# A change to a kernel

A Trainium2 kernel in Tile. Each change is traced through the code before it is run; then its result is given, and at the end why.

## The inputs

From the reference program:

~~~python
D_MODEL = 1024
BATCH = 1
SEQ = 2048
DEPTH = 1
HEAD_DIM = 64
A_HEADS = 6
A_WIDTH = A_HEADS * HEAD_DIM
DILATED_PATTERNS = ((128, 1), (512, 4), (2048, 16))
B_HEADS = 6
B_NOPE = 64
B_ROPE = 32
B_VDIM = 64
Q_RANK = 192
KV_RANK = 128
B_WIDTH = B_HEADS * B_VDIM
ROPE_THETA = 10000.0
QBLOCK = 128
C_GROUPS = 4
C_GROUP_DIM = 64
C_WIDTH = C_GROUPS * C_GROUP_DIM
CHUNK = 128
MIX_WIDTH = A_WIDTH + B_WIDTH + C_WIDTH
D_FF = 4 * D_MODEL
ALPHA = (2 * DEPTH) ** 0.25
BETA = (8 * DEPTH) ** -0.25
EPS = 1e-5
NEG_INF = -1e30
OFF_CQ = 3 * A_WIDTH
OFF_CKV = OFF_CQ + Q_RANK
OFF_KPE = OFF_CKV + KV_RANK
OFF_U = OFF_KPE + B_ROPE
OFF_V = OFF_U + C_WIDTH
P_IN = OFF_V + C_WIDTH
kernel_name = 'hybrid_dilated_mla_sgu_deepnorm_encoder'
_first_inputs = setup_inputs
_narrow_inputs = setup_inputs
~~~

The reference program's inputs, by name, type and shape:

~~~text
x: float32 [1, 2048, 1024]
w_in: float32 [1, 1024, 2016]
q_norm: float32 [1, 192]
w_q_up: float32 [1, 192, 576]
kv_norm: float32 [1, 128]
w_kv_up: float32 [1, 128, 768]
sgu_ln_g: float32 [1, 256]
sgu_ln_b: float32 [1, 256]
sgu_w: float32 [1, 4, 128, 128]
sgu_b: float32 [1, 4, 128]
mix_norm: float32 [1, 1024]
w_out: float32 [1, 1024, 1024]
ln1_g: float32 [1, 1024]
ln1_b: float32 [1, 1024]
w_ff1: float32 [1, 1024, 4096]
b_ff1: float32 [1, 4096]
w_ff2: float32 [1, 4096, 1024]
b_ff2: float32 [1, 1024]
ln2_g: float32 [1, 1024]
ln2_b: float32 [1, 1024]
~~~

## The kernel

This version passes the check below. Parts that the changes do not touch are left out, as marked.

~~~python
import math
import contextlib
from contextlib import ExitStack
import numpy as np
import concourse.bass as bass
import concourse.tile as tile
from concourse import mybir
from concourse._compat import with_exitstack
from concourse.masks import make_identity
F32 = mybir.dt.float32
F32R = mybir.dt.float32r
BF16 = mybir.dt.bfloat16
AF = mybir.ActivationFunctionType
ALU = mybir.AluOpType
AX = mybir.AxisListType
PSUM = bass.MemoryType.PSUM
DRAM = bass.MemoryType.DRAM
S = 2048
DM = 1024
DFF = 4096
P = 128
NH = 6
HD = 64
EPS = 1e-5
ALPHA = 2.0 ** 0.25
TB = 512
NB = S // TB
NT = S // P
KD = DM // P
SLOPES = [float(np.float32(2.0 ** (-8.0 * (i + 1) / NH))) for i in range(NH)]
DILS = (1, 4, 16)
BIG = 1e30
OFFX = 60
RB = 3
ME = 3
LLAG = 4
LATE_ROWS = 2
U_STEP = 1
U_LAST = 2
N_LAST = 3
M_STEP = 2
XR = 4
W_CUT = (0, 256, 512, 1024)
G_GAP = 5
G_STEP = 3
X_BUFS = 9
RATE_P = 2.1
RATE_D = 0.75
RATE_O = 2.8
D_WAIT = 14
D_LAG = 2
D_GAP = 0
D_PREP = 0
D_MAX = 3
D_MRATE = 2.2
MP = 4
ON_POOL = "qks"
ALAG = 0
HP_L = 0
HP_PG = 50
HP_PW = 0
HP_PE = 0
HP_LS = 20
HP_LE = 0
HP_LP = 0
HP_LM = 50
HP_LA = 0
HP_LV = 0
HP_LF = 0
HP_LQ = 100
HP_LK = 100
HP_DM = -100
HP_DR = 0
HP_DS = 0
HP_DT = 0
HP_DE = 0
HP_DV = 100
HP_DC = 0
M0_LAG = 3
HP = dict(L=HP_L, PG=HP_PG, PW=HP_PW, PE=HP_PE, LS=HP_LS, LE=HP_LE, LP=HP_LP, LM=HP_LM, LA=HP_LA, LV=HP_LV, LF=HP_LF, LQ=HP_LQ, LK=HP_LK, DM=HP_DM, DR=HP_DR, DS=HP_DS, DT=HP_DT, DE=HP_DE, DV=HP_DV, DC=HP_DC)
MS_C = None
MS_M = None
MS_F = None
QB = 3
SSB = "av"
PTB = ("av", "st")
PT_AV = 1920
X_EARLY = 5
Q_TO = 18
def f(ap):
    return ap.bitcast(F32)
@with_exitstack
def hybrid_layer(ctx: ExitStack, tc: tile.TileContext, a):
    nc = tc.nc
    act, dve, pool, pe, sp = nc.scalar, nc.vector, nc.gpsimd, nc.tensor, nc.sync
    def sbuf(es, name, side="left", bufs=1):
        return es.enter_context(tc.tile_pool(name=name, bufs=bufs, side=side, reuse_waits="tile"))
    cpool = sbuf(ctx, "const")
    sm = sbuf(ctx, "small", bufs=2)
    dpool = ctx.enter_context(tc.tile_pool(name="scratch", bufs=1, space=DRAM))
    ppool = ctx.enter_context(tc.tile_pool(name="psum", bufs=1, space=PSUM))
    BANKS = dict(st=3, mx=3, av=1, ac=1)
    def bank(kind, nm, shape=(P, TB)):
        return ppool.tile(list(shape), F32, tag=kind, name=nm, bufs=BANKS[kind])
    ident = cpool.tile([P, P], F32, name="ident")
    make_identity(nc, ident)
    ones = cpool.tile([P, 2], F32, name="ones")
    pool.memset(ones, 1.0)
    mhalf = cpool.tile([P, 16], F32, name="mhalf")
    pool.memset(mhalf, -0.5)
    dt_ = lambda shape, nm: dpool.tile(shape, F32, name=nm)
# ... lines 112 to 121 left out
    x1T_d = [dt_([P, KD, S // 2], f"x1T_d{i}") for i in range(2)]
    xb_d = [dt_([TB, DM], f"xb_d{i}") for i in range(NB)]
    xx_d = [dt_([P, 14, TB], f"xx_d{i}") for i in range(KD // 2)]
    vv_d = [[dt_([P, 14, TB], f"vv_d{c}{i}") for i in range(2)] for c in range(DFF // TB)]
    hid_d = [[dt_([P, 4, TB], f"hid_d{i}_{j}") for j in range(NB)] for i in range(8)]
    def hp(k):
        return tc.high_priority(HP[k]) if HP.get(k) else contextlib.nullcontext()
    def dma(out, in_):
        sp.dma_start(f(out) if out.dtype == F32R else out, f(in_) if in_.dtype == F32R else in_)
    def put(out, in_):
        act.dma_start(f(out) if out.dtype == F32R else out, f(in_) if in_.dtype == F32R else in_)
    def mm3(ps, wh, wl, xh, xl, first, last, reopen=False):
        pe.matmul(ps, wh, xh, start=first, stop=False, skip_group_check=reopen)
        pe.matmul(ps, wl, xh, start=False, stop=False, skip_group_check=reopen)
        pe.matmul(ps, wh, xl, start=False, stop=last, skip_group_check=reopen)
    def rstd(sp_pool, out, var, n, scale, tag):
        t = sp_pool.tile([P, 16], F32, tag=tag, name=tag)
        dve.tensor_scalar(t[:, :n], var, scale, EPS, ALU.mult, ALU.add)
        pool.tensor_tensor(out, t[:, :n], mhalf[:, :n], op=ALU.pow)
    def bcast(ap, n=P):
        return ap.to_broadcast([n, ap.shape[-1]])
    def spread(ps, cols):
        for j in range(cols.shape[-1]):
            pe.transpose(ps[:, j * P:(j + 1) * P], cols[:, j:j + 1].to_broadcast([P, P]), ident)
    def load_x(pl, b, eng, bufs, raw, nr, wait=()):
        xs = []
        for k in range(KD):
            if k < len(wait):
                wait[k]()
            xr = raw.tile([P, TB], F32, tag="xr", name=f"xr{b}_{k}", bufs=nr)
            dma(xr, a["xT"][:, k, b * TB:(b + 1) * TB])
            xh = pl.tile([P, TB], F32R, tag="xh", name=f"xh{b}_{k}", bufs=bufs)
            xl = pl.tile([P, TB], F32R, tag="xl", name=f"xl{b}_{k}", bufs=bufs)
# ... lines 155 to 158 left out
    def load_wf(pl, nm, src, tag, bufs, w=1024, two=False, raw=None):
        wr = (raw or pl).tile([P, 1024], F32, tag="wfr", name=f"wfr{nm}", bufs=2)
        if two:
            dma(wr[0:64, :w], src)
            dma(wr[64:128, :w], src)
        else:
            dma(wr[:, :w], src)
        wh = pl.tile([P, w], F32R, tag=f"{tag}h", name=f"{tag}h{nm}", bufs=bufs)
        wl = pl.tile([P, w], F32R, tag=f"{tag}l", name=f"{tag}l{nm}", bufs=bufs)
        act.copy(wh, wr[:, :w])
        dve.tensor_tensor(wl, wr[:, :w], f(wh), op=ALU.subtract)
        return wh, wl
    def latent_columns(xp):
        with ExitStack() as es:
# ... lines 173 to 176 left out
            def acc_bank(nm):
                count[0] += 1
                return bank(("st", "mx")[count[0] % 2], nm)
            gains = up.tile([P, 3], F32, name="gains")
            rr = {}
            def columns(b, xs, ws):
                craw = op.tile([P, 3, TB], F32, tag="craw", name=f"craw{b}")
                ssq = bank("av", f"ssq{b}", (P, 2, 4))
                sq = []
                for i in range(3):
# ... lines 187 to 191 left out
                    q = op.tile([P, TB], F32, tag="sq", name=f"sq{i}_{b}", bufs=3)
# ... lines 193 to 199 left out
                r = op.tile([P, 2, 4], F32, tag="rr", name=f"rr{b}")
# ... lines 201 to 204 left out
            def norm(b, craw):
                cn = [op.tile([P, 3, TB], F32R, tag=f"cn{x}", name=f"cn{x}{b}", bufs=1) for x in "hl"]
                for g, tiles in ((0, (0, 1)), (1, (2,))):
                    rb = acc_bank(f"rb{b}{g}")
                    spread(rb, rr[b][:, g])
                    for i in tiles:
                        h = cn[0][:, i]
                        cr = craw[:, i]
                        if i == 1:
                            cr = op.tile([P, TB], F32, tag="c1", name=f"c1{b}")
# ... lines 215 to 223 left out
            def spill(src, dst, nm):
                st = op.tile([P, TB], F32, tag="st", name=f"sp{nm}", bufs=4)
                act.copy(st, src)
                put(dst, st)
            def rotate(pe_, sw, rows, tb, dst, nm, cs):
                t1 = op.tile([P, TB], F32, tag="st", name=f"rt1{nm}", bufs=4)
                t2 = op.tile([P, TB], F32, tag="st", name=f"rt2{nm}", bufs=4)
                dve.tensor_tensor(t1[:rows], pe_, cs[0][:rows], op=ALU.mult)
                dve.tensor_tensor(t2[:rows], sw, cs[1][:rows], op=ALU.mult)
                dve.tensor_tensor(t1[:rows], t1[:rows], t2[:rows], op=ALU.add)
                dma(dst[0:rows, tb], t1[:rows])
            def up_project(b, craw, cn, ws):
                w0, w1, w2 = ws
                tb = slice(b * TB, (b + 1) * TB)
                cs = [op.tile([P, TB], F32, tag=f"tb{x}", name=f"tb{x}{b}") for x in "cs"]
                for x in range(2):
                    dma(cs[x], a["cs"][x][:, tb])
                kr = op.tile([P, TB], F32, tag="st", name=f"kr{b}", bufs=4)
                dve.tensor_copy(kr[0:32], craw[64:96, 1])
                ks = op.tile([P, TB], F32, tag="st", name=f"ks{b}", bufs=4)
# ... lines 244 to 267 left out
                for t in range(4):
# ... lines 269 to 271 left out
                    st = op.tile([P, TB], F32, tag="st", name=f"spv{b}_{t}", bufs=4)
# ... lines 273 to 275 left out
            def gating_columns(b, xs, t):
                tk = slice(t * P, (t + 1) * P)
                ps = acc_bank(f"psg{t}_{b}")
                for k in range(KD):
                    wh, wl = wg[k // 2]
                    kc = slice((k % 2) * 512, (k % 2) * 512 + 512)
                    mm3(ps, xs[k][0][:, tk], xs[k][1][:, tk], wh[:, kc], wl[:, kc], k == 0, k == KD - 1)
                    if k % 4 == 3:
                        yield
                u = op.tile([P, 512], F32, tag="gu", name=f"gu{t}_{b}")
                act.activation(u, ps, AF.Gelu_apprx_tanh)
                put(uv_d[b][:, t], u)
            raw = wp.tile([P, 1024], F32, tag="wfr", name="wfrc0", bufs=2)
            ws = [tuple(wp.tile([P, 1024], F32R, tag=f"wc{x}", name=f"wc{x}c0", bufs=7) for x in "hl")]
            def piece(i, j):
                dma(raw[:, i:j], a["wf"][0][:, i:j])
                act.copy(ws[0][0][:, i:j], raw[:, i:j])
                dve.tensor_tensor(ws[0][1][:, i:j], raw[:, i:j], f(ws[0][0][:, i:j]), op=ALU.subtract)
            first = [lambda i=i, j=j: piece(i, j) for i, j in zip(W_CUT, W_CUT[1:])]
            craw, uw, wg, work = {}, None, [], []
            def step(n=1):
                for _ in range(n):
                    if work and next(work[0], 1) == 1:
                        work.pop(0)
# ... lines 300 to 326 left out
    def projection(es, xp, xs):
        with es:
# ... lines 329 to 331 left out
            wsh = up.tile([P, 4, P], F32R, name="wsh")
            wsl = up.tile([P, 4, P], F32R, name="wsl")
            lng = up.tile([P, 256], F32, name="lng")
            lnb = up.tile([P, 256], F32, name="lnb")
            bs = up.tile([P, 4], F32, name="bs")
            def consts():
                dma(lng, bcast(a["sgu_g"]))
                dma(lnb, bcast(a["sgu_lb"]))
                dma(bs, a["sgu_bT"])
                wsr = op.tile([P, 4, P], F32, tag="st", name="wsr")
                dma(wsr, a["sguT"])
                act.copy(wsh, wsr)
                pool.tensor_tensor(wsl, wsr, f(wsh), op=ALU.subtract)
            def gate(b, UV):
                U, V = UV[:, :, 0:256], UV[:, :, 256:512]
                mv = op.tile([P, 4, 2], F32, tag="mv", name=f"mv{b}")
                for j in range(4):
                    bst = op.tile([P, 6], F32, tag="bst", name=f"bst{b}_{j}")
# ... lines 350 to 352 left out
                rv = op.tile([P, 4], F32, tag="rv", name=f"rv{b}")
                rstd(op, rv, mv[:, :, 1], 4, 1.0, "rst")
                vh = up.tile([P, 4, 256], F32R, tag="vh", name=f"vh{b}")
# ... lines 356 to 360 left out
                for q in range(2):
                    vl = up.tile([P, 4, P], F32R, tag="vl", name=f"vl{b}_{q}")
# ... lines 363 to 372 left out
                sc = op.tile([P, 4], F32, tag="sc", name=f"sc{b}")
                for j in range(4):
                    jk = op.tile([P, 256], F32, tag="jk", name=f"jk{b}_{j}", bufs=1)
                    act.activation(jk, U[:, j], AF.Square, accum_out=sc[:, j:j + 1])
                rc = op.tile([P, 4], F32, tag="rc", name=f"rc{b}")
# ... lines 378 to 382 left out
                for ft in range(2):
# ... lines 384 to 386 left out
                    st = op.tile([P, TB], F32, tag="st", name=f"sty{b}_{ft}")
# ... lines 388 to 390 left out
            def gates():
                for b in range(NB):
                    UV = up.tile([P, 4, 512], F32, tag="UV", name=f"UV{b}")
                    dma(UV, uv_d[b])
                    for _ in range(G_GAP):
                        yield
                    yield from gate(b, UV)
            def load_w(nm, src):
                w = src.shape[-1]
                wr = wp.tile([P, 768], F32, tag="wr", name=f"wr{nm}")
                dma(wr[:, :w], src)
                h = wp.tile([P, 768], F32R, tag="wh", name=f"wh{nm}", bufs=4)
                l = wp.tile([P, 768], F32R, tag="wl", name=f"wl{nm}", bufs=4)
                with hp("PW"):
                    act.copy(h[:, :w], wr[:, :w])
                    dve.tensor_tensor(l[:, :w], wr[:, :w], f(h[:, :w]), op=ALU.subtract)
                return h, l
            side = [gates()]
            def step_side():
                while side:
                    with hp("PG"):
                        if next(side[0], 1) == 1:
                            side.pop(0)
                        else:
                            return
            for b in (NB - 1, *range(NB - 1)):
# ... lines 417 to 419 left out
                for i in range(6):
# ... lines 421 to 433 left out
                    sh = op.tile([P, TB], F32R, tag="sh", name=f"sh{i}_{b}")
                    sl = op.tile([P, TB], F32R, tag="sl", name=f"sl{i}_{b}")
# ... lines 436 to 442 left out
                for t in range(4):
# ... lines 444 to 452 left out
                    va = op.tile([P, TB], F32, tag="st", name=f"va{b}_{t}")[:, :384]
# ... lines 454 to 459 left out
    def latent(done):
        SC = 96.0 ** -0.5
        LAG = LLAG
# ... lines 463 to 469 left out
        K = [[sets[i].tile([97, S], F32R, name=f"K{x}{i}") for x in "HL"] for i in range(2)]
        VV = {}
        vraw = {}
        def split_k(t, rows, raw, c):
            with hp("LK"):
                act.copy(t[0][rows, c], raw[rows])
                (pool if "k" in ON_POOL else dve).tensor_tensor(t[1][rows, c], raw[rows], f(t[0][rows, c]), op=ALU.subtract)
        def load_k(h, b):
            tb = slice(b * TB, (b + 1) * TB)
            raw = qp.tile([96, TB], F32, tag="raw", name=f"kr{h}_{b}", bufs=2)
            dma(raw[0:64], kn_d[h // 2][(h % 2) * 64:(h % 2) * 64 + 64, tb])
            rows = slice(0, 64)
            if h < 2:
                dma(raw[64:96], kp_d[:, tb])
                rows = slice(0, 96)
                if b == 0:
                    pool.memset(f(K[h][0][96:97]), 1.0)
            return lambda: split_k(K[h % 2], rows, raw, tb)
        def load_v(h, c):
            if c == 0:
                VV[h] = sets[h % 2].tile([P, NT, P], F32R, tag="VV", name=f"VV{h}")
            raw = qp.tile([P, 8, 64], F32, tag="vraw", name=f"vraw{h}_{c}", bufs=1)
            t = slice(8 * c, 8 * c + 8)
            dma(raw, vb_d[h // 2][:, t, (h % 2) * 64:(h % 2) * 64 + 64])
            def split():
                act.copy(VV[h][:, t, 0:64], raw)
                pool.tensor_tensor(VV[h][:, t, 64:128], raw, f(VV[h][:, t, 0:64]), op=ALU.subtract)
            return split
        def load_q(h, b):
            tb = slice(b * TB, (b + 1) * TB)
            s = dict(h=h, b=b)
            raw = qp.tile([96, TB], F32, tag="raw", name=f"qr{h}_{b}", bufs=2)
            dma(raw[0:64], qn_d[h // 2][(h % 2) * 64:(h % 2) * 64 + 64, tb])
            dma(raw[64:96], qp_d[h // 4][(h % 4) * 32:(h % 4) * 32 + 32, tb])
            for x in "HL":
                s["Q" + x] = qp.tile([97, TB], F32R, tag=f"Q{x}", name=f"Q{x}{h}_{b}")
            def split():
                with hp("LQ"):
                    act.copy(s["QH"][0:96], raw)
                    (pool if "q" in ON_POOL else dve).tensor_tensor(s["QL"][0:96], raw, f(s["QH"][0:96]), op=ALU.subtract)
            s["split"] = split
            s["m16"] = qp.tile([P, 4, 4], F32, tag="m16", name=f"m16{h}_{b}")
            s["c"] = 0
            return s
        def max_to(s, lim):
            kh = K[s["h"] % 2][0]
            while s["c"] < lim:
# ... lines 517 to 523 left out
                if c == 15:
                    m4 = qp.tile([P, 4], F32, tag="m4", name=f"m4{s['h']}_{s['b']}")
# ... lines 526 to 530 left out
        def score(s, kt):
# ... lines 532 to 540 left out
            pr = ep.tile([P, TB], F32, tag="pr", name=f"pr{nm}", bufs=MP)
            ph = ep.tile([P, TB], F32R, tag="ph", name=f"ph{nm}")
            pl = ep.tile([P, TB], F32R, tag="pl", name=f"pl{nm}")
# ... lines 544 to 553 left out
        def add_up(s, kt, pr):
            if kt == 0:
                s["pr"] = pr
                return
            old = s["pr"] if kt == 1 else s["ac"]
            if kt == 1:
                s["ac"] = bank("ac", f"acp{s['h']}_{s['b']}")
            if kt == NT - 1:
                s["ac"] = fp.tile([P, TB], F32, tag="ac", name=f"ac{s['h']}_{s['b']}", bufs=2)
            with hp("LA"):
                dve.tensor_tensor(s["ac"], old, pr, op=ALU.add)
        def value(s, kt, ph, pl):
            h, b = s["h"], s["b"]
            if kt == 0:
                s["av"] = bank("av", f"av{h}_{b}")
            with hp("LV"):
                pe.matmul(s["av"], VV[h][:, kt], ph, start=(kt == 0), stop=False)
                pe.matmul(s["av"], VV[h][:, kt], pl, start=False, stop=(kt == NT - 1))
            if kt == NT - 1:
                while sums and sums[0][0] is s:
                    add_up(*sums.pop(0))
                finish(s)
        due = []
        def finish(s):
            h, b = s["h"], s["b"]
            nm = f"{h}_{b}"
            y = fp.tile([64, TB], F32, tag="y", name=f"y{nm}", bufs=2)
# ... lines 581 to 583 left out
            rc = fp.tile([P, 4], F32, tag="rc", name=f"rc{nm}")
            def den():
                dn = bank("mx", f"dn{nm}", (P, 4))
                for j in range(4):
                    pe.matmul(dn[:, j:j + 1], s["ac"][:, j * P:(j + 1) * P], ones[:, 0:1], start=True, stop=True)
                dve.reciprocal(rc, dn)
            def store():
                rb = bank("mx", f"rb{nm}")
                spread(rb, rc)
                dve.tensor_tensor(y, y, rb[0:64], op=ALU.mult)
                r0 = (h % 2) * 64
                dma(y_d[3 + h // 2][b][r0:r0 + 64], y)
                done.add((h, b))
            due.append([2, den])
            due.append([4, store])
        def tick():
            for e in due:
                e[0] -= 1
            while due and due[0][0] <= 0:
                due.pop(0)[1]()
# ... lines 604 to 666 left out
    def dilated():
# ... lines 668 to 671 left out
        dp = es.enter_context(tc.tile_pool(name="ad", bufs=2, space=DRAM))
        D = fp.tile([P, 256], F32, name="D")
        dma(D, a["dist"])
        KB = fp.tile([65, S], F32R, name="KB")
        pool.memset(f(KB[64:65]), 1.0)
        def prep(h):
# ... lines 678 to 680 left out
            QA = qp.tile([P, S], F32R, tag="QA", name=f"QA{h}")
            QB = qp.tile([65, S], F32R, tag="QB", name=f"QB{h}")
            KA = qp.tile([P, S], F32R, tag="KA", name=f"KA{h}")
            s.update(QA=QA, QB=QB, KA=KA, KB=KB, V=[], bias=[])
            def load(c):
                cs_ = slice(c * 1024, (c + 1) * 1024)
                dma(QA[0:64, cs_], qa_d[hp][0][rows, cs_])
                dma(KA[0:64, cs_], ka_d[hp][0][rows, cs_])
                dma(QA[64:128, cs_], qa_d[hp][0][rows, cs_])
                dma(KA[64:128, cs_], ka_d[hp][1][rows, cs_])
                dma(QB[0:64, cs_], qa_d[hp][1][rows, cs_])
            s["parts"] = [lambda: load(0), lambda: load(1)]
            def rest():
                for p, d in enumerate(DILS):
                    bt = qp.tile([P, 256], F32, tag=f"bias{p}", name=f"bias{h}_{p}")
                    act.activation(bt, D, AF.Copy, scale=-8.0 * SLOPES[h] * d)
                    s["bias"].append(bt)
            s["parts"].insert(0, rest)
            def values(p):
                d = DILS[p]
                v = qp.tile([P, d, NT // d, 66], F32, tag=f"v{p}", name=f"v{h}_{p}", bufs=1)
                src = va_d[:, h * HD:(h + 1) * HD].rearrange("(n p r) c -> p r n c", r=d, p=P)
                pool.memset(v[:, :, :, 64:65], 1.0)
                for r in range(d if d == 4 else 1):
                    if d == 16:
                        dma(v[:, :, 0, 0:64], src[:, :, 0])
                    else:
                        dma(v[:, r, :, 0:64], src[:, r])
                s["V"].append(v.rearrange("p r n c -> p (r n) c")[:, :, 0:65])
            s["values"] = values
            s["mc"] = [qp.tile([P, 16], F32, tag=f"mc{p}", name=f"mc{h}_{p}") for p in range(3)]
            s["u"] = 0
            return s
        def tok(ap, d, r, i0, n):
            if d == 1:
                return ap[:, i0:i0 + n]
            return ap[:, r + i0 * d:r + (i0 + n - 1) * d + 1:d]
        def wide(p, tl, j):
            r, n, w0, w, o = tl[j]
            pitch = TB // len(tl)
            if p == 2:
                return 0, P, (j * pitch, j * pitch + (2 * P if j < len(tl) - 1 else P))
            return min(w0, S // DILS[p] - 256), 256, (j * pitch, j * pitch + 256)
        def cols(ap, p, tl, j):
            r, n, w0, w, o = tl[j]
            m0, m, (c0, c1) = wide(p, tl, j)
            if p == 2 and c1 - c0 > P:
                return ap.rearrange("p (i r) -> p r i", r=16)[:, r:r + 2, :]
            return tok(ap, DILS[p], r, m0, m)
        def bank_cols(ps, p, tl, j):
            m0, m, (c0, c1) = wide(p, tl, j)
            out = ps[:, c0:c1]
            return out.rearrange("p (r i) -> p r i", i=P) if p == 2 and c1 - c0 > P else out
        def at(p, tl, j):
            return wide(p, tl, j)[2][0] + tl[j][2] - wide(p, tl, j)[0]
        def tiles(p):
            d = DILS[p]
            L = S // d
            out = []
            for r in range(d):
                for n in range(L // P):
                    w0, w1 = max(0, n * P - 64), min(L, n * P + 192)
                    out.append((r, n, w0, w1 - w0, w0 - (n * P - 64)))
            return out
# ... lines 745 to 750 left out
        NU = len(units)
        NU0 = sum(u[0] == 0 for u in units)
        def max_to(s, lim):
            while s["u"] < lim:
# ... lines 755 to 758 left out
                with hp("DM"):
# ... lines 760 to 762 left out
                    for j, (r, n, w0, w, o) in enumerate(tl):
                        col = {0: n, 1: n * 4 + r, 2: r}[p]
                        jk = ep.tile([P, 256], BF16, tag="jk", name=f"jk{s['h']}_{u}_{j}", bufs=1)
# ... lines 766 to 772 left out
        def first_max(s):
            h = s["h"]
            md = s["md"] = dp.tile([3, S], F32, tag="md", name=f"md{h}")
            ps = bank("mx", f"amt{h}")
            mt = qp.tile([16, P], F32, tag="mt", name=f"amt{h}s", bufs=1)
            pe.transpose(ps[0:16, 0:P], s["mc"][0], ident)
            act.copy(mt, ps[0:16, 0:P])
            dma(md[0:1].rearrange("o (n p) -> (o n) p", p=P), mt)
        def max_done(s):
# ... lines 782 to 784 left out
            m3 = qp.tile([P, 3, 16], F32, tag="m3", name=f"m3{h}")
            dma(m3, md.rearrange("t (p r) -> p t r", p=P))
            mm = qp.tile([P, 16], F32R, tag="mm", name=f"mm{h}")
            def row():
                with hp("DR"):
                    dve.tensor_reduce(mm, m3.rearrange("p t r -> p r t"), AX.X, ALU.max, negate=True)
                    mr = dp.tile([1, S], F32, tag="mr", name=f"amr{h}")
                    dma(mr.rearrange("o (p r) -> (o p) r", p=P), f(mm))
                    dma(f(s["QB"][64:65, :]), mr)
            due.append([2, row])
        due = []
        def tick():
            for e in due:
                e[0] -= 1
            while due and due[0][0] <= 0:
                due.pop(0)[1]()
# ... lines 801 to 819 left out
        first, last = {}, {}
# ... lines 821 to 823 left out
        def score(s, u):
# ... lines 825 to 834 left out
            tt = ep.tile([P, TB], F32, tag="tt", name=f"tt{nm}", bufs=2)
            pr = ep.tile([P, TB], F32, tag="pr", name=f"apr{nm}", bufs=D_LAG + 1)
# ... lines 837 to 891 left out
        def finish(s):
            h, acc = s["h"], s["acc"]
            dd = dp.tile([1, S], F32, tag="dd", name=f"dd{h}")
            dma(dd, acc[64:65, :])
            dc = fp.tile([P, 16], F32, tag="dc", name=f"dc{h}")
            dma(dc, dd.rearrange("o (p r) -> (o p) r", p=P))
            rc = fp.tile([P, 16], F32, tag="rc", name=f"arc{h}")
            rd = dp.tile([1, S], F32, tag="rd", name=f"ard{h}")
            def inv():
                dve.reciprocal(rc, dc)
                dma(rd.rearrange("o (p r) -> (o p) r", p=P), rc)
            def store(q):
                rb = ep.tile([64, TB], F32, tag="rb", name=f"arb{h}_{q}", bufs=RB)
                qs = slice(q * TB, (q + 1) * TB)
                dma(rb, bcast(rd[:, qs], 64))
                (pool if "s" in ON_POOL else dve).tensor_tensor(acc[0:64, qs], acc[0:64, qs], rb, op=ALU.mult)
                r0 = (h % 2) * 64
                dma(y_d[h // 2][q][r0:r0 + 64], acc[0:64, qs])
# ... lines 910 to 922 left out
        for h in range(NH):
# ... lines 924 to 930 left out
            cur["acc"] = fp.tile([65, S], F32, tag="acc", name=f"acc{h}", bufs=2)
# ... lines 932 to 959 left out
    def mixers(first):
        stg = a.get("stages", "cpldof")
        done = set()
        A = latent(done) if "l" in stg else None
# ... lines 964 to 977 left out
        def loop():
            nonlocal A, early, acc
            while A is not None or fillers:
# ... lines 981 to 983 left out
                with hp("L"):
                    if A is not None and next(A, 1) == 1:
                        A = None
# ... lines 987 to 996 left out
        def rest():
            for _ in ffn or ():
                pass
        sched(MS_F, rest)
    def layer_norm(t, sums, g, b, nm, junk, store, eng, stats=None, mul=None):
        nm_ = sm.tile([P, 1], F32, tag="lm", name=f"lm{nm}", bufs=4)
        vs = sm.tile([P, 2], F32, tag="lv", name=f"lv{nm}", bufs=4)
        r = sm.tile([P, 1], F32, tag="lr", name=f"lr{nm}", bufs=4)
        nr = sm.tile([P, 1], F32, tag="ln", name=f"ln{nm}", bufs=4)
        def mean():
            if stats is not None:
                dve.bn_aggr(vs, stats)
                dve.tensor_scalar(nm_, vs[:, 0:1], -1.0, 0.0, ALU.mult, ALU.add)
                return
            dve.tensor_scalar(nm_, sums[:, 0:1], sums[:, 1:2], -1.0 / DM, ALU.add, ALU.mult)
            for n in range(2):
                act.activation(junk(f"lj{nm}{n}"), t[n], AF.Square, bias=nm_, accum_out=vs[:, n:n + 1])
        def scale():
            if stats is not None:
                rstd(sm, r, vs[:, 1:2], 1, 1.0, "lrs")
            else:
                v = sm.tile([P, 1], F32, tag="lw", name=f"lw{nm}")
                dve.tensor_tensor(v, vs[:, 0:1], vs[:, 1:2], op=ALU.add)
                rstd(sm, r, v, 1, 1.0 / DM, "lrs")
            dve.tensor_tensor(nr, nm_, r, op=ALU.mult)
        def apply():
            dve.scalar_tensor_tensor(t[0], t[0], nm_, g[0], ALU.add, ALU.mult)
            act.activation(t[1], t[1], AF.Identity, bias=nr, scale=r)
            dve.scalar_tensor_tensor(t[0], t[0], r, b[0], ALU.mult, ALU.add)
            (mul or pool).tensor_tensor(t[1], t[1], g[1], op=ALU.mult)
            eng.tensor_tensor(t[1], t[1], b[1], op=ALU.add)
            store()
        return [mean, scale, apply]
    def out_projection(done):
        OB = 256
# ... lines 1032 to 1040 left out
        mix = rp.tile([P, 8], F32, name="mix")
        dma(mix, a["mixT"])
        def page(pl, tag, nm, bufs, dt=F32, w=TB):
            return pl.tile([P, w], dt, tag=tag, name=nm, bufs=bufs)
        def ht(nm):
            return page(hp, "ht", nm, 8)
        def rows(src, nm):
            out = []
            for n in range(2):
                t = rp.tile([P, TB], F32, name=f"{nm}{n}")
                dma(t, bcast(src[:, n * TB:(n + 1) * TB]))
                out.append(t)
            return out
        wo = {}
        def load_w(k, n):
            wr = ht(f"wor{k}_{n}")
            dma(wr, a["w_out"][k * P:(k + 1) * P, n * TB:(n + 1) * TB])
            h, l = page(wp, "wo", f"woh{k}_{n}", 32, F32R), page(wp, "wo", f"wol{k}_{n}", 32, F32R)
            def split():
                act.activation(h, wr, AF.Copy, scale=mix[:, k:k + 1])
                dve.scalar_tensor_tensor(l, wr, mix[:, k:k + 1], f(h), ALU.mult, ALU.subtract)
            wo[k, n] = h, l
            return split
        blocks = {}
        def raws(ob):
# ... lines 1066 to 1082 left out
            r = sm.tile([P, 4], F32, tag="r", name=f"orr{ob}")
# ... lines 1084 to 1089 left out
        def operand(ob, k):
            yr, rb, ys = blocks[ob]
            t = yr[k]
            if k < 6:
                g = k // 3
                pool.tensor_tensor(t, t, rb[:, g * OB:(g + 1) * OB], op=ALU.mult)
            hl = page(op, "y", f"y{ob}_{k}", 11, F32R)
            act.copy(hl[:, 0:OB], t)
            (pool if k % 2 else dve).tensor_tensor(hl[:, OB:], t, f(hl[:, 0:OB]), op=ALU.subtract)
            ys[k] = hl
        due = []
        def tick():
            for e in due:
                e[0] -= 1
            while due and due[0][0] <= 0:
                due.pop(0)[1]()
        def store(ob, t, xt):
            row = ob * OB + t * P
            for q in range(2):
                pt = bank(PTB[q] if (NH - 1, NB - 1) in done and row >= PT_AV else "mx", f"pt{row}_{q}")
                for j in range(4):
                    pe.transpose(pt[:, j * P:(j + 1) * P], xt[q][:, j * P:(j + 1) * P], ident)
                st = ht(f"xT{row}_{q}")
                act.copy(st, pt)
                r0 = row % 1024
                dma(x1T_d[row // 1024][:, 4 * q:4 * q + 4, r0:r0 + P], st.rearrange("p (k c) -> p k c", c=P))
            for n in range(2):
                dve.scalar_tensor_tensor(xt[n], xt[n], ALPHA, bff2[n], ALU.mult, ALU.add)
                dma(xb_d[row // TB][row % TB:row % TB + P, n * TB:(n + 1) * TB], xt[n])
            if row + P == S // 2:
                done.add("half")
        NO = S // OB
# ... lines 1122 to 1133 left out
        def advance(ob):
            if ob >= NO or not ready(ob):
                return
            if ob not in blocks:
                raws(ob)
                todo.extend([None] * 5 + [lambda k=k: operand(ob, k) for k in (6, 7, 0, 1, 2, 3, 4, 5)])
            elif todo:
                e = todo.pop(0)
                if e is not None:
                    e()
        last = []
        for ob in range(NO):
# ... lines 1146 to 1153 left out
            for t in range(2):
                row = ob * OB + t * P
                xt = []
                sums = sm.tile([P, 2], F32, tag="sums", name=f"sums{row}", bufs=4)
# ... lines 1158 to 1188 left out
    PAGES = dict(X=32, X1=8, X2=8, X4=8, wc=10, wr=8, sx=3, ht=10, xr=12)
    ORDER = ((1, "a"), (5, "c"), (6, "a"), (3, "c"), (7, "a"), (2, "b"), (4, "a"))
    FRESH = (1, 5, 2)
    LAST = ((1, "a"), (5, "c"), (2, "b"), (6, "a"), (3, "c"), (7, "a"), (4, "a"))
    def feed_forward(done):
        with ExitStack() as es:
            pr = sbuf(es, "fr", "right")
            pools = {}
            bf1 = pr.tile([P, DFF // P], F32, name="bf1")
            dma(bf1, a["b_ff1T"])
            def page(kind, nm, dt=F32):
                return pools.get(kind, pr).tile([P, TB], dt, tag=kind, name=nm, bufs=PAGES[kind])
            def parts(kind, raw, nm, eng):
                h, l = page(kind, f"{nm}h", F32R), page(kind, f"{nm}l", F32R)
                act.copy(h, raw)
                eng.tensor_tensor(l, raw, f(h), op=ALU.subtract)
                return h, l
            def combine(kind, x, y, op, nm, eng):
                t = page(kind, nm)
                eng.tensor_tensor(t, x, y, op=op)
                return t
            def row_pages(kind, src, nm):
                out = []
                for n in range(2):
                    t = page(kind, f"{nm}{n}")
                    dma(t, bcast(src[:, n * TB:(n + 1) * TB]))
                    out.append(t)
                return out
            def load_page(kind, src, nm, view=None):
                t = page(kind, nm)
                dma(t if view is None else t.rearrange("p (k c) -> p k c", c=view), src)
                return t
            def left(A, kind, nm, pools, kinds=None):
                out, t = {}, {}
                def put_(p, raw):
                    out[p] = parts((kinds or {}).get(p, kind), raw, f"{nm}{p}", pool if p in pools else dve)
                def p5():
                    t[0] = combine("sx", A[1, 0], A[1, 1], ALU.add, f"{nm}s", pool)
                    put_(5, t[0])
                def p6():
                    pool.tensor_tensor(t[0], t[0], A[0, 0], op=ALU.subtract)
                    put_(6, t[0])
                def p3():
                    pool.tensor_tensor(t[0], A[0, 1], t[0], op=ALU.subtract)
                    put_(3, t[0])
                def p7():
                    pool.tensor_tensor(A[0, 0], A[0, 0], A[1, 0], op=ALU.subtract)
                    put_(7, A[0, 0])
                return out, {1: lambda: put_(1, A[0, 0]), 5: p5, 6: p6, 3: p3, 7: p7,
                             2: lambda: put_(2, A[0, 1]), 4: lambda: put_(4, A[1, 1])}
            def right(B, n, nm, late):
                out = {}
                def put_(p, raws):
                    kind = {1: "X1", 2: "X2", 4: "xr" if n == 2 else "X4"}.get(p, "X")
                    out[p] = [parts(kind, raws[i], f"{nm}{p}{i}", dve) for i in range(n)]
                def sub(o, x, y):
                    for i in range(n):
                        (dve if i % 2 else pool).tensor_tensor(o[i], x[i], y[i], op=ALU.subtract)
                def p5():
                    sub(B[0, 0], B[0, 1], B[0, 0])
                    put_(5, B[0, 0])
                def p6():
                    sub(B[0, 0], B[1, 1], B[0, 0])
                    put_(6, B[0, 0])
                def p7():
                    sub(B[0, 1], B[1, 1], B[0, 1])
                    put_(7, B[0, 1])
                    late()
                def p4():
                    sub(B[0, 0], B[1, 0], B[0, 0])
                    put_(4, B[0, 0])
                return out, {1: lambda: put_(1, B[0, 0]), 5: p5, 6: p6, 3: lambda: put_(3, B[1, 1]), 7: p7,
                             2: lambda: put_(2, B[1, 0]), 4: p4}
            turn = [0]
            def first_bank(nm):
                turn[0] += 1
                return bank("mx" if turn[0] % 4 else "ac", nm)
            def hidden_rounds(bf1):
                rounds = []
                for hf in range(2):
                    big = {}
                    for c in range(DFF // 256):
                        rounds.append(hidden_round(hf, c, big, bf1))
                return rounds
            def hidden_round(hf, c, big, bf1):
# ... lines 1274 to 1277 left out
                def load_x(k, b):
                    big["B"][k, b] = [load_page("xr", x1T_d[hf][:, 4 * k + i, b * TB:(b + 1) * TB], f"x{hf}{k}{b}{i}")
                                      for i in range(4)]
                if c == 0 and hf:
                    big["X"] = {}
                    preps.insert(0, {p: (lambda p=p: fetch(big["X"], p, {1: "X1", 2: "X2", 4: "X4"}.get(p, "X"), xx_d, "X1"))
                                     for p in KEPT})
                elif c == 0:
                    big["B"] = {}
                    big["X"], bp = right(big["B"], 4, f"X{hf}", lambda: load_x(1, 0))
                    preps.insert(0, bp)
                def load():
                    for j in range(2):
                        for k in range(2):
                            A[j, k] = load_page("wr", a["w1"][2 * c + j][:, 4 * k * P:4 * (k + 1) * P], f"A{nm}{j}{k}")
                    if c == 0 and not hf:
                        for k, b in ((0, 0), (0, 1), (1, 1)):
                            load_x(k, b)
                bias = [bf1[:, 2 * c + j:2 * c + j + 1] for j in range(2)]
                def store(j, b, u):
                    ft = 2 * c + j
                    dma(hid_d[ft // 4][2 * hf + b][:, ft % 4], u)
                def square(j, b, u):
                    dve.scalar_tensor_tensor(u, u, 0.0, u, ALU.max, ALU.mult)
                    store(j, b, u)
                def run(p, bk, second=False):
                    if p in FRESH:
# ... lines 1305 to 1320 left out
                    elif p == 7:
                        pool.tensor_tensor(acc[7], acc[7], acc[5], op=ALU.add)
                        square(1, 1, acc[7])
                    elif p == 2:
                        dve.tensor_tensor(acc[1], acc[1], ps, op=ALU.add)
                        square(0, 0, acc[1])
                    elif p == 4:
                        t = page("ht", f"t4{nm}")
                        act.activation(t, ps, AF.Relu, bias=bias[1])
                        act.activation(t, t, AF.Square)
                        store(1, 0, t)
                return load, preps, run
            KEPT = (1, 5, 6, 4, 2, 7, 3)
            def kept_right(source, dst, nm):
                done_ = []
                def store():
                    while done_:
                        d, t = done_.pop(0)
                        dma(d, t)
                B = {(k, b): load_page("xr", source(k, b), f"{nm}{k}{b}") for k, b in ((0, 0), (1, 0), (0, 1), (1, 1))}
                yield
                for n, p in enumerate(KEPT):
                    raw = B[{1: (0, 0), 5: (0, 0), 6: (0, 0), 4: (0, 0), 2: (1, 0), 7: (0, 1), 3: (1, 1)}[p]]
                    x = {5: (0, 1), 6: (1, 1), 4: (1, 0), 7: (1, 1)}.get(p)
                    if x:
                        (pool if p in (5, 4) else dve).tensor_tensor(raw, B[x], raw, op=ALU.subtract)
                    h = page("xr", f"{nm}{p}h", F32R)
                    act.copy(h, raw)
                    l = page("xr", f"{nm}{p}l", F32R) if n < 3 else raw.bitcast(F32R)
                    dve.tensor_tensor(l, raw, f(h), op=ALU.subtract)
                    store()
                    done_.extend([(dst[:, 2 * n], h), (dst[:, 2 * n + 1], l)])
                    yield
                store()
                yield
            def first_right():
                for i in range(KD // 2):
                    yield from kept_right(lambda k, b: x1T_d[1][:, 4 * k + i, b * TB:(b + 1) * TB], xx_d[i], f"U{i}")
            def second_right():
                for c in range(DFF // TB):
                    for i in range(2):
                        r0 = lambda k: (4 * c + 2 * k + i) * P
                        yield from kept_right(lambda k, b: a["w_ff2"][r0(k):r0(k) + P, b * TB:(b + 1) * TB], vv_d[c][i], f"V{c}{i}")
            def fetch(out, p, kind, src, nm):
                n = 2 * KEPT.index(p)
                out[p] = []
                for i, d in enumerate(src):
                    hl = [page(kind, f"{nm}{p}{i}{x}", F32R) for x in "hl"]
                    for x in range(2):
                        dma(hl[x], d[:, n + x])
                    out[p].append(hl)
            def second_rounds():
                acc, late, gb = {}, [], {}
                rounds = []
                for c in range(DFF // TB):
                    big = {}
                    for g in range(4):
                        rounds.append(second_round(c, g, big, acc, late, gb))
                return rounds, late
            def second_round(c, g, big, acc, late, gb):
                nm = f"{c}_{g}"
                end = c == DFF // TB - 1
                A, bks = {}, {}
                H, prep = left(A, "wc", f"H{nm}", (3, 7, 2, 4), {2: "ht", 4: "ht"})
                preps = [prep]
                if g == 0:
                    big["W"] = {}
                    preps.insert(0, {p: (lambda p=p: fetch(big["W"], p, {1: "X1", 2: "X2", 4: "xr"}.get(p, "X"), vv_d[c], f"V{c}"))
                                     for p in KEPT})
                if c == 0 and g == 0:
                    order = []
# ... lines 1392 to 1394 left out
                    def residual(lo, hi):
                        for m, n in order[lo:hi]:
                            acc[m, n] = load_page({0: "X1", 20: "X2", 24: "X4"}.get(lo, "X"), xb_d[m // 4][(m % 4) * P:(m % 4 + 1) * P, n * TB:(n + 1) * TB], f"acc{m}{n}")
                    preps.append({p: (lambda i=i: residual(4 * i, 4 * i + (8 if i == 6 else 4)))
                                  for i, p in enumerate((1, 5, 6, 3, 7, 2, 4))})
                def load():
                    for j in range(2):
                        for k in range(2):
                            A[j, k] = load_page("wr", hid_d[c][g][:, 2 * k:2 * k + 2, 256 * j:256 * j + 256], f"A{nm}{j}{k}", 256)
                    if end and g == 1:
                        gb["g"] = row_pages("xr", a["ln2_g"], "g2")
                        gb["b"] = row_pages("xr", a["ln2_b"], "b2")
                sums, norms = {}, []
                def run(p, bk):
                    for i in range(2):
# ... lines 1410 to 1423 left out
                        if g == 3:
                            dve.tensor_tensor(t, ps, t, op=ALU.add)
                            if m not in sums:
                                sums[m] = sm.tile([P, 2, 6], F32, tag="stats", name=f"fs{m}", bufs=4)
                            dve.bn_stats(sums[m][:, n], t)
                        else:
                            if m not in sums:
                                sums[m] = sm.tile([P, 2], F32, tag="sums", name=f"fs{m}", bufs=4)
                            dve.scalar_tensor_tensor(t, ps, 1.0, t, ALU.mult, ALU.add, accum_out=sums[m][:, n:n + 1])
                        if p == ((3 if j == 0 else 4) if end and g == 3 else 2 if j == 0 else 4):
                            def store(m=m):
                                for n in range(2):
                                    dma(a["out"][m * P:(m + 1) * P, n * TB:(n + 1) * TB], acc[m, n])
                            norms.append(layer_norm([acc[m, 0], acc[m, 1]], sums[m], gb["g"], gb["b"], f"b{m}", lambda nm: page("sx", nm), store, dve if m >= 14 else pool,
                                                    sums[m] if g == 3 else None))
                    if norms and (len(norms) == 4 or g == 3):
# ... lines 1440 to 1446 left out
            def prepare(r, p):
                if r < len(rounds):
                    for e in rounds[r][1]:
                        e[p]()
# ... lines 1451 to 1454 left out
            for _ in range(5):
                wpreps.pop(0)()
            yield
            pools["X1"] = sbuf(es, "fx1", "right")
# ... lines 1459 to 1471 left out
            pools["X2"] = pools["X4"] = sbuf(es, "fx4")
            for i, (p, bk) in enumerate(ORDER):
                if i >= max(X_EARLY, 1):
                    with tc.high_priority(OFFX):
                        xprep[p]()
                for _ in range(2):
                    if wpreps and i:
                        wpreps.pop(0)()
            for e in wpreps:
                e()
            rounds[2][0]()
            for i, (p, bk) in enumerate(ORDER):
                if i >= 2:
                    rounds[0][2](p, bk)
# ... lines 1486 to 1489 left out
            ahead = second_right()
            first = len(rounds) - 4 * (DFF // TB)
            early = first_right()
            early_slots = {(r, i) for r in range(3, 12) for i in (0, 2, 4, 6)}
            slots = {(r, i) for r in range(first - 11, first - 2) for i in (1, 4)}
            slots |= {(first + 4 * c + g, i) for c in range(DFF // TB - 1) for g in range(3) for i in range(1, 7)}
            half = DFF // 256
            groups, r = [], 2
            while r < len(rounds):
                n = 2 if r in (half - 2, half) else 1
                groups.append(range(r, r + n))
                r += n
            for k, g in enumerate(groups):
                for i, (p, bk) in enumerate(LAST if final in g else ORDER):
                    for r in g:
                        if len(g) > 1:
# ... lines 1506 to 1511 left out
                    r = g[0]
                    if (r, i) in slots:
                        next(ahead)
                    if (r, i) in early_slots:
                        next(early)
                    for _ in range(3 if r == final else 2):
                        if late and (i < 6 or r == final):
                            e = late.pop(0)
                            if e:
                                e()
# ... lines 1522 to 1527 left out
    def sched(names, fn):
        if names is None:
            return fn()
        with tc.manual_schedule(engines={getattr(mybir.EngineType, n) for n in names.split()} if names else None):
            return fn()
    stages = a.get("stages", "cpldof")
    for d, s in a.get("feed", {}).items():
        for t, src in s(locals()):
            dma(t, src)
    es = ExitStack()
    xp = sbuf(es, "x")
    first = (es, xp, sched(MS_C, lambda: latent_columns(xp)))
    mixers(first)
    for d, s in a.get("dump", {}).items():
        for t, dst in s(locals()):
            dma(dst, t)
def _layout(v):
    c = np.ascontiguousarray
# ... lines 1546 to 1550 left out
    cols = np.concatenate([np.arange(cq, cq + 192), np.arange(kpe, kpe + 32), kpe + swap,
                           np.arange(ckv, ckv + 128), np.arange(0, 768)])
    wf = w[:, cols].reshape(KD, P, 9, P).transpose(2, 1, 0, 3).reshape(9, P, KD * P)
    rows = lambda t: c(t.reshape(KD, P, -1).transpose(1, 0, 2).reshape(P, -1))
    wq = n["w_q_up"][0].reshape(192, NH, 96)
    qpe, qsw = wq[:, :, 64:], wq[:, :, 64 + swap]
# ... lines 1557 to 1561 left out
    gain[:, 1] = np.tile(n["q_norm"][0][128:], 2)
# ... lines 1563 to 1567 left out
    off = np.where(off <= 64, off, np.float32(BIG)).astype(np.float32)
    row = lambda k: n[k].reshape(1, -1)
    return dict(
        x=x, xT=c(x.T.reshape(KD, P, S).transpose(1, 0, 2)), wf=c(wf), wg=rows(w[:, 1504:2016]), wv=rows(w[:, 768:1152]),
        wq0=c(wq[:128]), wq1=c(wq[128:]), wkv=c(np.concatenate([wkv[:, :, 0].reshape(128, 384), wkv[:, :, 1].reshape(128, 384)], axis=1)),
        cgain=gain, cs=c(np.stack([np.tile(np.concatenate([co, co]), (4, 1)), np.tile(np.concatenate([-si, si]), (4, 1))])), dist=off,
        sguT=c(n["sgu_w"][0].transpose(2, 0, 1)), sgu_bT=c(n["sgu_b"][0].T), sgu_g=row("sgu_ln_g"), sgu_lb=row("sgu_ln_b"),
        mixT=c(n["mix_norm"][0].reshape(8, P).T), w_out=n["w_out"][0], ln1_g=row("ln1_g"), ln1_b=row("ln1_b"),
        w1=c(n["w_ff1"][0].reshape(KD, P, DFF // P, P).transpose(2, 1, 0, 3).reshape(DFF // P, P, KD * P)), b_ff1T=c(n["b_ff1"][0].reshape(DFF // P, P).T),
        w_ff2=n["w_ff2"][0], b_ff2=row("b_ff2"), ln2_g=row("ln2_g"), ln2_b=row("ln2_b"),
    )
def kernel(**inputs):
    import concourse.bacc as bacc
    from concourse.bass_utils import run_bass_kernel_spmd
    nc = bacc.Bacc("TRN2", target_bir_lowering=False, num_devices=1)
    arrays, args = {}, {}
    for name, t in _layout(inputs).items():
        t = np.ascontiguousarray(t)
        arrays[f"in_{name}"] = t
        args[name] = nc.dram_tensor(f"in_{name}", t.shape, mybir.dt.from_np(t.dtype), kind="ExternalInput").ap()
    args["out"] = nc.dram_tensor("out_0", (S, DM), F32, kind="ExternalOutput").ap()
# ... lines 1589 to 1593 left out
~~~

## The check

Each version is built for the chip and then run in the instruction-level simulator with its race detector on. The run must end, and the outputs must be finite and agree with the reference within bounds. A version can fail by a data race, a semaphore race, a deadlock, NaN or inf, wrong values, a read of memory that it has not written, or a refusal by the build. The simulator fills memory that was never written with NaN and refuses most reads of bytes that still belong to an earlier tile. Tile gives a tile its slot at its first write; tiles of one tag take their slots in the order in which the code first writes them, while other ready work may be reordered; a deadlock over slots is found when the kernel is built.

## Change 1, to the kernel above

~~~diff
--- before.py
+++ after.py
@@ -1331,36 +1331,58 @@
                         store(1, 0, t)
                 return load, preps, run
             KEPT = (1, 5, 6, 4, 2, 7, 3)
-            def kept_right(source, dst, nm):
-                done_ = []
-                def store():
-                    while done_:
-                        d, t = done_.pop(0)
-                        dma(d, t)
+            def kept_right(source, dst, nm, other, done_):
                 B = {(k, b): load_page("xr", source(k, b), f"{nm}{k}{b}") for k, b in ((0, 0), (1, 0), (0, 1), (1, 1))}
-                yield
-                for n, p in enumerate(KEPT):
-                    raw = B[{1: (0, 0), 5: (0, 0), 6: (0, 0), 4: (0, 0), 2: (1, 0), 7: (0, 1), 3: (1, 1)}[p]]
-                    x = {5: (0, 1), 6: (1, 1), 4: (1, 0), 7: (1, 1)}.get(p)
-                    if x:
-                        (pool if p in (5, 4) else dve).tensor_tensor(raw, B[x], raw, op=ALU.subtract)
+                at = {1: (0, 0), 5: (0, 0), 6: (0, 0), 4: (0, 0), 2: (1, 0), 7: (0, 1), 3: (1, 1)}
+                def sub(p, eng):
+                    eng.tensor_tensor(B[at[p]], B[{5: (0, 1), 6: (1, 1), 4: (1, 0), 7: (1, 1)}[p]], B[at[p]], op=ALU.subtract)
+                def split(p):
+                    n, raw = KEPT.index(p), B[at[p]]
                     h = page("xr", f"{nm}{p}h", F32R)
                     act.copy(h, raw)
                     l = page("xr", f"{nm}{p}l", F32R) if n < 3 else raw.bitcast(F32R)
                     dve.tensor_tensor(l, raw, f(h), op=ALU.subtract)
-                    store()
+                    flush(done_)
                     done_.extend([(dst[:, 2 * n], h), (dst[:, 2 * n + 1], l)])
+                yield
+                split(1)
+                yield
+                sub(5, other)
+                yield
+                split(5)
+                yield
+                sub(6, dve)
+                yield
+                split(6)
+                sub(7, dve)
+                yield
+                sub(4, other)
+                yield
+                for p in (4, 2, 7, 3):
+                    split(p)
+                    if p != 3:
+                        yield
+            def flush(done_):
+                while done_:
+                    d, t = done_.pop(0)
+                    dma(d, t)
+            def first_right():
+                done_ = []
+                for i in range(KD // 2):
+                    yield from kept_right(lambda k, b: x1T_d[1][:, 4 * k + i, b * TB:(b + 1) * TB], xx_d[i], f"U{i}", dve, done_)
                     yield
-                store()
+                flush(done_)
                 yield
-            def first_right():
-                for i in range(KD // 2):
-                    yield from kept_right(lambda k, b: x1T_d[1][:, 4 * k + i, b * TB:(b + 1) * TB], xx_d[i], f"U{i}")
             def second_right():
+                done_ = []
                 for c in range(DFF // TB):
                     for i in range(2):
                         r0 = lambda k: (4 * c + 2 * k + i) * P
-                        yield from kept_right(lambda k, b: a["w_ff2"][r0(k):r0(k) + P, b * TB:(b + 1) * TB], vv_d[c][i], f"V{c}{i}")
+                        yield from kept_right(lambda k, b: a["w_ff2"][r0(k):r0(k) + P, b * TB:(b + 1) * TB], vv_d[c][i],
+                                              f"V{c}{i}", pool, done_)
+                        yield
+                    flush(done_)
+                    yield
             def fetch(out, p, kind, src, nm):
                 n = 2 * KEPT.index(p)
                 out[p] = []
@@ -1489,10 +1511,10 @@
             final = len(rounds) - 1
             ahead = second_right()
             first = len(rounds) - 4 * (DFF // TB)
+            slots = set([(r, i) for r in range(first - 12, first - 1) for i in (1, 4)][:21])
+            slots |= {(first + 4 * c + g, i) for c in range(DFF // TB - 1) for g in range(3) for i in range(7)}
             early = first_right()
-            early_slots = {(r, i) for r in range(3, 12) for i in (0, 2, 4, 6)}
-            slots = {(r, i) for r in range(first - 11, first - 2) for i in (1, 4)}
-            slots |= {(first + 4 * c + g, i) for c in range(DFF // TB - 1) for g in range(3) for i in range(1, 7)}
+            early_slots = {(r, i) for r in range(3, 13) for i in (0, 2, 4, 6)} | {(13, 1)}
             half = DFF // 256
             groups, r = [], 2
             while r < len(rounds):
~~~

### Trace

1. The diff, hunk by hunk.
   - `kept_right` gains the parameters `other` and `done_`. Its loop over `KEPT` becomes explicit `sub`/`split` calls. Tag "xr" (`PAGES` gives 12) and the DRAM tiles `dst[:, 0..13]` are touched.
   - The local `store()` becomes the shared `flush(done_)`, and the flush at the end of each `kept_right` goes.
   - `first_right` has one `done_` for four passes, with one flush and yield at the end. It passes `dve`.
   - `second_right` has one `done_`, a yield after each pass, and a flush and yield per `c`. It passes `pool`.
   - `slots` and `early_slots` are recounted.
   - No PSUM bank, shape or explicit semaphore changes.

2. Are the values the same? The old loop computed, in place in B00, p5 = B01−B00, then p6 = B11−B00, then p4 = B10−B00. In B01 it computed p7 = B11−B01.
   - In the new order `split(1)` reads the original B00. `sub(5, other)` reads the original B01, and `split(5)` follows. `sub(6, dve)` and `split(6)` come next.
   - `sub(7, dve)` changes B01, which only `sub(5)` had needed before. `sub(4, other)` then changes B00 after `split(6)` has read it.
   - The operand order `B[x] − B[at[p]]` is kept, so all seven values match the old ones.

3. Does an in-place low part destroy an operand? `l = ... if n < 3 else raw.bitcast(F32R)`, with n = 3..6 for p = 4, 2, 7, 3.
   - `split(4)` overwrites B00, which has no later reader but its DMA. `split(2)` overwrites B10, whose last other reader is `sub(4)`, already traced.
   - `split(7)` overwrites B01. `split(3)` overwrites B11 after `sub(6)` and `sub(7)`.
   - The index `n = KEPT.index(p)` gives 0, 1, 2, 3, 4, 5, 6, so `dst[:, 2*n]` and `2*n+1` cover 0..13. `fetch` reads `2 * KEPT.index(p)`, the same place.

4. Yields per pass. One comes after the loads, then one each after `split(1)`, `sub(5)`, `split(5)`, `sub(6)` and the line group `split(6); sub(7); sub(4)`. That is six. The loop yields after 4, 2 and 7, making nine, and `split(3)` runs on into the caller's `yield`, the tenth.
   - `first_right`: 4·10 + 1 = 41. `early_slots`: rounds 3..12 are ten rounds of four, 40, plus `(13, 1)`, 41. The 41st call does `flush(done_)` and reaches the last yield, so no StopIteration occurs and nothing is left unflushed.
   - The old count was 4·9 = 36 against 9·4 = 36, which agrees with the passing code.

5. `second_right`: 2·10 + 1 = 21 per `c`, and 168 for eight.
   - There are 16 hidden rounds per half and 32 second rounds, so `len(rounds)` is 64 and `first` is 32. `range(20, 31)` times two is 22 pairs, and the slice `[:21]` drops (30, 4). Then 7·3·7 = 147, and 21 + 147 = 168.
   - The tuples are distinct, so the set keeps them all.

6. Is each slot visited? The loop uses `r = g[0]`, so a second member of a pair would be missed. Pairs start at `half - 2` = 14 and at 16: (14, 15) and (16, 17). Rounds 3..13, 20..30 and 32..62 are single groups. i runs 0..6. No pair swallows a slot.

7. Is `xx_d` written before it is fetched? Round 16 has `fetch(big["X"], p, ..., xx_d, "X1")` in its preps, with round index 16.
   - The flush that writes the last two slices of `xx_d[3]` is traced at (13, 1), before the group (14, 15) begins. The old last flush was at (11, 6).
   - The call sites of `prepare` in the group loop are left out. A preparation during the group before round 16 comes after the flush, and X1's 8 pages already hold one four-tile set of h and l until round 15's use ends.

8. Is `vv_d` written before its fetch? c = 0 ends on its 21st slot, (30, 1), including the flush. Round 32 is prepared one group earlier, in 31. For c = 1 the 21 slots are rounds 32, 33, 34 at i = 0..6, ending at (34, 6), the same point as the old 18 slots with i = 1..6. c = 7 ends at (58, 6), and its rounds start at 60. Each flush thus precedes round 4c+31, and a delayed DMA never crosses a `c`.

9. Between passes within one `c`, the pair for p = 3 stays in `done_` until `split(1)` of the next pass. Can that hold too many "xr" pages?
   - In second rounds `fetch` takes kind "xr" for p = 4: two sources, h and l, 4 pages kept for the four rounds of `c`. That leaves 12 − 4 = 8.
   - First pass: B 4, plus h1, l1 = 6; `split(5)` adds 2 before its flush, 8. `split(6)` adds two after the DMAs of p1 are traced, so 4 + 2 + 2 = 8. `split(4)`: 4 + 2 + 1 = 7, then 6's pair flushes. `split(2)`: 6. `split(7)`: B10, B01, B11, h2, h7 = 5. `split(3)`: B01, B11, h7, h3 = 4 before the flush, then B11 and h3.
   - Next pass: those 2, plus 4 loads = 6, plus h1 and l1 = 8, then `flush(done_)` frees the old pair. The peak is exactly 8, within what remains. The flush DMAs also depend only on the splits already traced, not on the new pages.

10. Extra "xr" users. The last `c` loads four `row_pages("xr", ...)` at `end and g == 1`, round 61, when `ahead` ended at (58, 6). In rounds 3..13 no printed second-round fetch is active. `load_x` pages belong to `c == 0` of the first half, and early passes start at round 3 as before. Moving c = 1's loads to (32, 0) adds 4 pages to the 4 of V0's p = 4, far below 12.

11. Late binding: `lambda k, b: x1T_d[1][:, 4 * k + i, ...]` is evaluated in the first `next` of its pass, when `B` is built, with i current. `r0` is rebound per pass and likewise used only there. `flush` is defined after `kept_right` in the same scope and looked up when called, by which time it exists. `at` and `sub` are locals. `first` is set on the line before the new `slots`.

12. Engines: `sub` runs fp32 SBUF `tensor_tensor` on `dve` or `pool`, never PSUM, which GpSimd cannot touch by the Trainium skill's PSUM page. All pages start at partition 0, so the VectorE rule on inputs starting in different quadrants is not met. Neighbours such as `sub(7)` after `split(6)` and `sub(4)` share pages only through tracked tiles. Cross-engine sub-to-split order is drawn from those accesses, and no explicit wait was removed; the old `store()` carried only DMAs.

13. Does the deferred DMA read changed bytes? Between `split(p)` and its flush nothing writes h or l. B11's pending low part is untouched, since the next pass loads new tiles named by another `nm`, and its slot is not released until that DMA.

14. Weighing: the riskiest new access is the DMA of p = 3's pages carried past the next pass's loads. The line `flush(done_)` in `split`, together with the flush after each `c` and the one at (13, 1), closes it, with the page peak at 8. The left-out `prepare` call sites remain the residue. The forecast is that the version passes.

Verdict before the run: it passes the check (chance of passing: 90 in 100).

### Result

The version produced NaN or inf.

~~~text
NonfiniteError: xx_d3_143 has 65536 nan elements, 100%
~~~

## Trying a fix

The message names a page of `xx_d[3]`, 65536 = 128 × 512 elements, all NaN: it was never written. Step 4 miscounts the yields. There is one after `sub(7, dve)` and another after `sub(4, other)`, so a pass has ten of its own and the caller's makes eleven. `first_right` then needs 4·11 + 1 = 45 calls, but `early_slots` holds 41. Call 41 is the eighth of the last pass: `split(4)` flushes p = 6, and slices 6 to 13 of `xx_d[3]` stay unwritten. `second_right` has the same slip: 23 calls per `c` against 21 slots, so it falls further behind with each `c`. The repair must make a pass ten calls. Dropping the yield between the two subtractions mends both generators; 23 calls would not fit the 21 places of three rounds.

~~~diff
--- before.py
+++ after.py
@@ -1356,5 +1356,4 @@
                 split(6)
                 sub(7, dve)
-                yield
                 sub(4, other)
                 yield
~~~

A pass now takes ten calls. `first_right` yields 41 times, ending with its flush at (13, 1); `second_right` yields 21 times per `c`, 168 in all, matching `slots`. The subtractions keep their order and operands. Pages of tag "xr" peak at 8, beside the 4 fetched for p = 4, which is all 12. That full tag and the unprinted calls of `prepare` are the remaining risks; both look small. Chance of passing: 90 in 100.

The patched version passed the check.

The run confirms that a pass of ten calls finishes the writes of both generators; the patched version was not run on a chip. The patch cures the fault. It gives up one pause, so `sub(7, dve)` and `sub(4, other)` are traced in one call. "The repair must make a pass ten calls" is too strong: that holds for the printed slots, and `early_slots` could gain four for `first_right`. Dropping another `yield` of the pass would give the same counts.

## Why change 1 failed

The rule that decides the case comes from the code: a generator driven by a fixed set of slots must be resumed until it has passed its last write, or the writes left over are never traced. Here the last flush stands just before the last yield, so the slots must be as many as the yields. What protected these lines before the change was that equality, 36 resumptions for 36 slots in `first_right`.

A chip would be harmed too, by the code: it would load whatever HBM held there. Not run. That unwritten memory is NaN comes from the stated check.

The trace in hindsight. Step 4 went wrong: "`sub(6)` and the line group `split(6); sub(7); sub(4)`. That is six." The agreement of 41 with 41 was accepted on a misread list; copying the printed lines one by one would have shown the second `yield`.

Step 5 inherits the slip: eight `c` take 184 calls against 168 slots. Steps 7 and 8 then place flushes too early. The final flush at `(13, 1)` never happens. Call 21 of `second_right`, at `(30, 1)`, only reaches `split(7)` of the second pass, so slices 10 to 13 of `vv_d[0][1]` are still unwritten when round 32 begins. The trace missed that second shortage as well, and the patched version removes it, since 2·10 + 1 = 21. Step 10's "`ahead` ended at (58, 6)" is false for the same reason: the slots end there, but the generator is left unfinished. Its placing of the loads of c = 1 at `(32, 0)` is false too: calls 22 and 23 still belong to c = 0, so those loads come at `(32, 2)`. Step 14 rests on these counts.

To carry over. When a generator is driven by a fixed set of slots and its yields are rearranged, count each printed `yield` per pass, the caller's included, and compare the total with the slots. An exhausted slot list silently leaves the remaining writes untraced.
